# A change to a kernel

A Trainium2 kernel in raw Bass. Each change is traced through the code before it is run; then its result is given, and at the end why.

## The inputs

From the reference program:

~~~python
D_MODEL = 1024
BATCH = 1
SEQ = 512
DEPTH = 1
CTX_LEN = 256
GRID_W = 64
EPS = 1e-6
CHUNK = 128
A_GROUPS = 8
A_WIDTH = 1024
A_GROUP_DIM = A_WIDTH // A_GROUPS
N_HEADS = 16
N_KV_HEADS = 4
HEAD_DIM = 64
B_WIDTH = N_HEADS * HEAD_DIM
KV_WIDTH = N_KV_HEADS * HEAD_DIM
WINDOW = 128
BLOCK = 128
ROPE_BASE = 10000.0
N_EXPERTS = 16
CAPACITY_FACTOR = 2
D_EXPERT = 2048
OFF_U = 0
OFF_VA = OFF_U + A_WIDTH
OFF_Q = OFF_VA + A_WIDTH
OFF_K = OFF_Q + B_WIDTH
OFF_VB = OFF_K + KV_WIDTH
OFF_GATE = OFF_VB + KV_WIDTH
IN_COLS = OFF_GATE + 2 * D_MODEL
N_META = 16
N_DIR = 2
RWKV_HEADS = 8
RWKV_WIDTH = RWKV_HEADS * HEAD_DIM
DECAY_LORA = 64
ICL_LORA = 64
GATE_LORA = 160
LNX_EPS = 64e-5
ATTN_Q_HEADS = 8
ATTN_KV_HEADS = 2
ATTN_GROUP = ATTN_Q_HEADS // ATTN_KV_HEADS
ATTN_Q_WIDTH = ATTN_Q_HEADS * HEAD_DIM
ATTN_KV_WIDTH = ATTN_KV_HEADS * HEAD_DIM
Q_BLOCK = 128
ROPE_THETA = 10000.0
AXIS_DIM = HEAD_DIM // 2
AXIS_FREQS = AXIS_DIM // 2
D_FF = 4 * D_MODEL
NORM_EPS = 1e-6
def setup_inputs(seed=0):
    out = dict(first_inputs(seed))
    for name, value in second_inputs(seed + 1).items():
        if name != "x":
            out[name + "_2"] = value
    for name, value in third_inputs(seed + 2).items():
        if name != "x":
            out[name + "_3"] = value
    return out
def setup_inputs(seed=0):
    import zlib
    import numpy as np
    out = dict(_drawn_inputs(seed))
    spreads = {}
    factors = {'norm1_g': 2.829,
     'b_merge_gate': 8.0,
     'gmlp_ln_g': 4.497,
     'gmlp_ln_b': 8.0,
     'b_spatial': 8.0,
     'attn_sink': 64.0,
     'norm2_g': 3.139,
     'k_norm_g_2': 2.892,
     'pre_norm_3': 8.0,
     'post_norm_3': 8.0,
     'even_conv_b_3': 64.0,
     'ret_gn_3': 200.0,
     'q_a_norm_3': 8.0,
     'kv_a_norm_3': 8.0}
    for name, (base, spread) in spreads.items():
        noise = np.random.default_rng([zlib.crc32(name.encode()), seed]).standard_normal(out[name].shape)
        drawn = base * np.exp(spread * noise) if base else spread * noise
        out[name] = __import__('jax').numpy.asarray(drawn.astype(out[name].dtype))
    for name, factor in factors.items():
        out[name] = (out[name] * factor).astype(out[name].dtype)
    return out
~~~

## The kernel

This version passes the check below. Parts that the changes do not touch are left out, as marked.

~~~python
from contextlib import ExitStack, contextmanager
import numpy as np
import concourse.bass as bass
from concourse import mybir
ALU = mybir.AluOpType
ACT = mybir.ActivationFunctionType
AX = mybir.AxisListType
F32 = mybir.dt.float32
I32 = mybir.dt.int32
P = 128
D = 1024
KC = D // P
# ... lines 13 to 16 left out
SLOTS = 4
# ... lines 18 to 54 left out
    before = np.where(a[None] >= a[:, None], 0, neg)
    after = np.where(a[None] <= a[:, None], 0, neg)
    return [*grid_tables(), ("window", np.concatenate([before, np.zeros((P, P)), after, np.zeros((P, CTX))], 1)),
            ("late", np.concatenate([before, np.zeros((P, P + CTX))], 1)), ("iota", np.tile(np.arange(1, CAP + 1), (P, 1)))]
def second_constants():
    p, f = np.arange(P)[:, None] % LB, np.arange(LB)[None]
    before = [p < f, p > f]
# ... lines 62 to 84 left out
    at, where = 0, {}
# ... lines 86 to 97 left out
        self.sem, self.base, self.sent = sem, 0, 0
# ... lines 99 to 101 left out
    def at(self, n):
        return self.base + n
# ... lines 104 to 108 left out
        self.engine, self.count = engine, count
# ... lines 110 to 112 left out
class Core:
    def __init__(self, nc, ctx, dram):
# ... lines 115 to 119 left out
        self.slab = [self.slabs[:, i * self.slab_cols:(i + 1) * self.slab_cols] for i in range(7)]
# ... lines 121 to 127 left out
        self.work = sb("work", [P, 2300])
        self.psum = ctx.enter_context(nc.psum_tensor("banks", [P, BANKS * 512], F32))
        self.bank = [self.psum[:, 512 * i:512 * i + 512] for i in range(BANKS)]
# ... lines 131 to 175 left out
        at = self.pcols[name] + i
        return self.param[rows, at:at + 1]
    def use_params(self, which, at=0):
        first = at
# ... lines 180 to 209 left out
        self.slot, self.turn, self.before, last, turns = [], [], [], {}, [0] * slots
# ... lines 211 to 218 left out
    def issue_weights(self, engine, upto):
        limit = len(self.tiles) if self.weight_limit is None else self.weight_limit
        while self.issued < limit:
# ... lines 222 to 227 left out
            to = self.ring_tile(n)[:, 0:kc, 0:cw] if kc <= KC else self.deep_tile(n, kc)
# ... lines 229 to 238 left out
    def stage(self):
# ... lines 240 to 245 left out
class DenseStage:
    def __init__(self, core, jobs, banks=range(BANKS), before=(), lanes=(), loads=(), pool_too=False):
        self.pool_too, self.later = pool_too, 0
        self.core, self.banks, self.before, self.lanes, self.loads = core, list(banks), before, lanes, loads
        self.ready = {}
        self.emptied = {"act": core.read_act, "dve": core.read_dve}
        self.work, self.units, self.first = [], [], {}
# ... lines 253 to 272 left out
    def after(self, name, i, other, j, by=1):
        self.ready[self.first[name] + i] = [lambda pe, k: self.wait_evicted(pe, other, j + by * k)]
    def wait_evicted(self, engine, name, i):
        unit = self.units[self.first[name] + i]
        sem = self.emptied[unit["by"]]
        engine.wait_ge(sem.sem, sem.at(unit["nth"]))
    def tensor(self, pe):
        core = self.core
        at = 0
        for group, gs in self.work:
            kcs = sum(kc for _, _, kc, _ in group)
            for n, kk0, kc, cw in group:
                core.weight_ready(pe, n)
                w = core.ring_tile(n)
                for i, u in enumerate(gs):
# ... lines 288 to 291 left out
                    for k in range(kc):
# ... lines 293 to 296 left out
                        to = out if g == 1 else out[32 * (k % g):32 * (k % g) + 32]
# ... lines 298 to 304 left out
    def evictions(self, which, engine):
        core = self.core
        for group, gs in self.work:
            for t in range(len(group)):
                for u in gs:
                    if t == len(group) - 1:
                        if u["by"] == which:
# ... lines 312 to 315 left out
                            u["evict"](which, u["bank"][0:u["m"], 0:u["nn"]]).then_inc(self.emptied[which].sem, self.emptied[which].add(1))
# ... lines 317 to 320 left out
    def woven(self, name, engine, main):
# ... lines 322 to 325 left out
        lanes = [(skip + later, (step for side in sides for step in side.steps(name, engine))) for skip, sides in self.lanes]
        for i, _ in enumerate(main):
# ... lines 328 to 330 left out
        for _, lane in lanes:
            for _ in lane:
                pass
    def run(self):
        core = self.core
        with core.stage() as block:
            @block.tensor
            def _(pe):
                self.woven("pe", pe, self.tensor(pe))
            @block.sync
            def _(sp):
                for dst, src in self.loads:
                    sp.dma_start(dst, src).then_inc(core.loaded.sem, core.loaded.add(16))
                core.done = self.last_tile + 1
                core.issue_weights(sp, core.done)
                if self.transfers:
                    self.transfers(sp)
                if self.loads:
                    sp.wait_ge(core.loaded.sem, core.loaded.at(16 * len(self.loads)))
            @block.scalar
            def _(act):
                self.woven("act", act, self.evictions("act", act))
            @block.vector
            def _(dve):
                self.woven("dve", dve, self.evictions("dve", dve))
            if self.pool_too:
                @block.gpsimd
                def _(pool):
                    self.woven("pool", pool, self.units)
# ... lines 360 to 388 left out
def units_of(x, tokens, read, by="act", post=None, first=0):
    def groups_for(c0, cw):
        for c in range(0, cw, P):
            m = min(P, cw - c)
            for t0, t1 in splits_of(tokens):
                ch = first + (c0 + c) // P
                yield (m, t1 - t0, lambda w, k, kk, c=c, m=m, t0=t0, t1=t1: (w[:, k, c:c + m], x(kk)[:, t0:t1]), by,
                       lambda eng, ps, ch=ch, t0=t0, t1=t1: read(eng, ps, ch, t0, t1),
                       post and (post[0], lambda eng, ch=ch, t0=t0, t1=t1: post[1](eng, ch, t0, t1)))
    return groups_for
# ... lines 399 to 402 left out
class Norm(Side):
    def __init__(self, core, sems, x, kc, tokens, squares, out, gain, n, eps=1e-6, shift=None, square=None, post=None, banks=(0, 2, 6),
                 keep=None, root_at=32):
        self.parted = False
        self.core, self.s, self.x, self.kc, self.tokens, self.squares, self.out = core, core.side[sems], x, kc, tokens, squares, out
        self.gain, self.n, self.eps, self.shift, self.square, self.post = gain, n, eps, shift, square, post
        self.wide = min(4, kc) if kc != 3 else 2
        bank = lambda i: core.psum[:, 512 * i:]
        self.part, self.sums, self.spread = bank(banks[0])[:, 0:tokens], bank(banks[1]), bank(banks[2])[:, 0:tokens]
# ... lines 412 to 414 left out
        sem = self.s["shifted" if self.shift else "chunk"]
# ... lines 416 to 426 left out
        core, s, mm, tokens = self.core, self.s, self.core.nc.tensor.matmul, self.tokens
# ... lines 428 to 439 left out
        for i, (t0, m) in enumerate(token_tiles(tokens)):
# ... lines 441 to 444 left out
        core, s, mm, tokens = self.core, self.s, self.core.nc.tensor.matmul, self.tokens
        if not self.parted:
            pe.wait_ge(s["inverse"].sem, s["inverse"].at(1))
        for i, (t0, m) in enumerate(token_tiles(tokens)):
# ... lines 449 to 452 left out
    def act_sums(self, act):
        core, s, nc, tokens = self.core, self.s, self.core.nc, self.tokens
        if self.square == "act":
            for k in range(self.kc):
                self.x_ready(act, k)
                nc.scalar.activation(self.squares[:, k, 0:tokens], self.x[:, k, 0:tokens], ACT.Square).then_inc(s["squared"].sem, s["squared"].add(1))
        rows = slice(0, 32 * self.wide)
        act.wait_ge(s["summed"].sem, s["summed"].at(1))
        nc.scalar.copy(self.keep[rows], self.part[rows]).then_inc(s["kept"].sem, s["kept"].add(1))
# ... lines 462 to 480 left out
        core, s, nc, tokens = self.core, self.s, self.core.nc, self.tokens
# ... lines 482 to 503 left out
                self.post(k).then_inc(s["step"].sem, s["step"].add(1))
# ... lines 505 to 512 left out
class TwoNorms(Side):
    def __init__(self, core, sems, x, squares, gain_squared, gain, out, keeps, root, meta=None):
        self.core, self.s, self.x, self.squares, self.gain_squared, self.gain, self.out = core, core.side[sems], x, squares, gain_squared, gain, out
        self.keeps, self.meta = keeps, meta
        self.part, self.sums, self.second = core.bank[0:2], core.bank[2], core.bank[3]
        self.first, self.both, self.spread_meta = core.bank[5], core.bank[7], core.bank[6][:, SEQ - META:SEQ]
# ... lines 519 to 522 left out
        core, s, mm = self.core, self.s, self.core.nc.tensor.matmul
# ... lines 524 to 543 left out
        for to, r in ((self.both, self.r12), (self.first, self.r1)):
# ... lines 545 to 548 left out
    def act(self, act):
        core, s, nc = self.core, self.s, self.core.nc
        act.wait_ge(s["summed"].sem, s["summed"].at(1))
        nc.scalar.copy(self.keeps[0], self.part[0]).then_inc(s["kept"].sem, s["kept"].add(1))
# ... lines 553 to 559 left out
    def dve(self, dve):
        s, nc = self.s, self.core.nc
        step = Chain(dve, s["step"])
# ... lines 563 to 567 left out
        nc.vector.tensor_copy(self.keeps[1], self.part[1]).then_inc(s["shifted"].sem, s["shifted"].add(1))
# ... lines 569 to 598 left out
        self.core, self.s, self.x, self.gain, self.out = core, core.side[sems], x, gain, out
# ... lines 600 to 604 left out
        core, s, mm, ident = self.core, self.s, self.core.nc.tensor.matmul, self.core.c("common", "ident")
# ... lines 606 to 617 left out
class HeadNorm(Side):
    def __init__(self, core, sems, x, chunks, tokens, squares, keep, sel, pick, per, n, eps, gain, out, banks, root, first=None,
                 after=None, scale=None, floor=None):
        self.after, self.scale, self.floor = after, scale, floor
        self.core, self.s, self.x, self.chunks, self.tokens, self.squares, self.keep = core, core.side[sems], x, chunks, tokens, squares, keep
        self.sel, self.pick, self.per, self.n, self.eps, self.gain, self.out, self.root = sel, pick, per, n, eps, gain, out, root
        self.groups = [range(c, min(c + 4, chunks)) for c in range(0, chunks, 4)]
        bank = lambda i: core.psum[:, 512 * i:]
        self.part, self.sums, self.spread = bank(banks[0])[:, 0:tokens], bank(banks[1]), [bank(b)[:, 0:tokens] for b in banks[2:]]
        self.first = first
# ... lines 628 to 630 left out
        core, s, mm, tokens, per = self.core, self.s, self.core.nc.tensor.matmul, self.tokens, self.per
# ... lines 632 to 663 left out
    def act(self, act):
        core, s, nc, tokens = self.core, self.s, self.core.nc, self.tokens
        for i, cs in enumerate(self.groups):
# ... lines 667 to 674 left out
            nc.scalar.copy(self.keep[rows], self.part[rows]).then_inc(s["kept"].sem, s["kept"].add(1))
# ... lines 676 to 687 left out
        core, s, nc, tokens = self.core, self.s, self.core.nc, self.tokens
        for _ in self.groups:
# ... lines 690 to 699 left out
            ins.then_inc(s["step"].sem, s["step"].add(1))
            dve.wait_ge(s["step"].sem, s["step"].at(1))
        for at in roots:
# ... lines 703 to 715 left out
        self.core, self.s, self.x, self.chunks, self.tokens, self.sel, self.n = core, core.side[sems], x, chunks, tokens, sel, n
        self.sums = [core.psum[:, 512 * b:512 * b + tokens] for b in banks]
    def pe(self, pe):
        core, s = self.core, self.s
# ... lines 720 to 737 left out
class Rope(Side):
    def __init__(self, core, sems, x, chunks, tokens, rot, cos, sin, banks, tmp, first=None):
        self.core, self.s, self.x, self.chunks, self.tokens = core, core.side[sems], x, chunks, tokens
        self.rot, self.cos, self.sin, self.first = rot, cos, sin, first
        self.turned = [core.psum[:, 512 * b:512 * b + tokens] for b in banks]
        self.tmp = tmp
    def pe(self, pe):
        core, s = self.core, self.s
        for c in range(self.chunks):
            if self.first:
                self.first(pe, c)
            if c >= len(self.turned):
                pe.wait_ge(s["chunk"].sem, s["chunk"].at(c - len(self.turned) + 1))
# ... lines 751 to 757 left out
    def dve(self, dve):
        core, s, nc = self.core, self.s, self.core.nc
        step = Chain(dve, s["step"])
        n = self.tokens
        for c in range(self.chunks):
            x = self.x[:, c, 0:n]
            dve.wait_ge(s["spread"].sem, s["spread"].at(c + 1))
            nc.vector.tensor_tensor(self.tmp, self.turned[c % len(self.turned)], self.sin, ALU.mult).then_inc(s["chunk"].sem, s["chunk"].add(1))
# ... lines 766 to 773 left out
        for _ in range(self.n):
# ... lines 775 to 778 left out
        self.core, self.s, self.x, self.out, self.chunks, self.tokens, self.first = core, core.side[sems], x, out, chunks, tokens, first
        self.swapped = [core.psum[:, 512 * b:512 * b + tokens] for b in banks]
    def pe(self, pe):
        core, s = self.core, self.s
# ... lines 783 to 801 left out
def token_groups(x, tokens, c, cw, read, by, c0=0):
    for t in range(0, tokens, P):
        m = min(P, tokens - t)
        yield (m, cw, lambda w, k, kk, t=t, m=m: (x[:, kk, t:t + m], w[:, k, c:c + cw]), by,
               lambda eng, ps, t=t // P: read(eng, ps, t, c0))
def copy_to(core, dst):
    def read(eng, ps, ch, t0, t1):
        to = dst[0:ps.shape[0], ch, t0:t1]
        if eng == "act":
            return core.nc.scalar.copy(to, ps)
        return core.nc.vector.tensor_copy(to, ps)
    return read
def root(core, out, sums, n, eps):
    return core.nc.scalar.activation(out, sums, ACT.Sqrt, scale=1.0 / n, bias=core.eps[eps][0:out.shape[0]])
# ... lines 816 to 825 left out
        self.tensor, self.at = tensor, at
# ... lines 827 to 829 left out
def attention(core, pairs, scale, rows, probs, dv, base=0, gate=None, rest=None):
# ... lines 831 to 836 left out
        core.att[k] for k in ("s_ready", "s_read", "m_ready", "e_ready", "n_ready", "t_ready", "t_read", "o_ready", "o_read"))
    score = [core.psum[:, 1024 * h:1024 * (h + 1)] for h in range(2)]
    turned, result = core.psum[:, 4 * 512:7 * 512], core.bank[7]
    TAIL, R = 1024, 1280
    rest = probs if rest is None else [At(t, TAIL) for t in rest]
    with core.stage() as block:
        @block.tensor
        def _(pe):
# ... lines 845 to 886 left out
            def values(i):
# ... lines 888 to 892 left out
                def product(h, b):
                    v, kp = heads[h][4][b]
                    at = 512 * h + b * P if b < 4 else TAIL + P * h
                    to = out[64 * h:64 * h + 64, 0:m] if one_pass else out[:, P * h:P * h + m]
# ... lines 897 to 957 left out
        def _(act):
# ... lines 959 to 965 left out
            def copy_turned(i, h):
# ... lines 967 to 972 left out
                nc.scalar.copy(blocks(probs[i % 2]), blocks(turned)).then_inc(t_read.sem, t_read.add(1))
            def copy_rest(i):
# ... lines 975 to 985 left out
                nc.scalar.copy(rest[i % 2][:, a:b], turned[:, a:b]).then_inc(t_read.sem, t_read.add(1))
# ... lines 987 to 996 left out
class AdaTurn(Side):
    def __init__(self, core, rows, bank, at, evicted, slots):
        self.core, self.rows, self.bank, self.at, self.evicted, self.slots = core, rows, bank, at, evicted, slots
    def pe(self, pe):
        core, mm = self.core, self.core.nc.tensor.matmul
        i = 0
        for slot in range(self.slots):
            if slot in self.at:
# ... lines 1005 to 1008 left out
                last.then_inc(core.ada["turned"].sem, core.ada["turned"].add(1))
# ... lines 1010 to 1012 left out
        for _ in range(self.slots):
            yield
    dve = act
class ChannelMix(Side):
    def __init__(self, core, va, u, ws, bsB, mixed, consts, sums, square, banks, banks_free, u_ready, va_ready):
        self.banks_free = banks_free
        self.core, self.va, self.u, self.ws, self.bsB, self.mixed, self.consts, self.sums, self.square = core, va, u, ws, bsB, mixed, consts, sums, square
# ... lines 1020 to 1041 left out
    def act(self, act):
# ... lines 1043 to 1048 left out
        for t in range(4):
            act.wait_ge(m["centred"].sem, m["centred"].at(t + 1))
# ... lines 1051 to 1062 left out
    def dve(self, dve):
# ... lines 1064 to 1067 left out
        for t in range(4):
# ... lines 1069 to 1072 left out
            nc.vector.tensor_scalar(self.va[:, t, :], self.va[:, t, :], mean, None, ALU.subtract).then_inc(m["centred"].sem, m["centred"].add(1))
# ... lines 1074 to 1079 left out
        for t in range(4):
            dve.wait_ge(m["centred"].sem, m["centred"].at(4))
# ... lines 1082 to 1099 left out
def first_block(core):
    nc, dram = core.nc, core.dram
    X, H, S2, S3, S4, S5, S6 = [s[:, :].rearrange("p (k t) -> p k t", k=KC) for s in core.slab]
# ... lines 1103 to 1105 left out
    spare = core.ring[SLOTS - 1][:, :, :]
# ... lines 1107 to 1127 left out
    with core.stage() as block:
# ... lines 1129 to 1138 left out
        def _(pe):
# ... lines 1140 to 1157 left out
            mm.then_inc(core.ada["turned"].sem, core.ada["turned"].add(1))
# ... lines 1159 to 1171 left out
        def _(dve):
            for e, at in core.eps.items():
                nc.vector.memset(at, e)
            nc.vector.memset(core.work[:, 1536:1792], 0.0).then_inc(core.ada["cleared"].sem, core.ada["cleared"].add(1))
# ... lines 1176 to 1181 left out
            dve.wait_ge(core.ada["turned"].sem, core.ada["turned"].at(1))
# ... lines 1183 to 1194 left out
    q, u, yb = S5[:, :, 0:SEQ], S6[:, :, 0:SEQ], S5[:, :, 0:SEQ]
    va = flat[2][:, 0:4 * D].rearrange("p (t c) -> p t c", t=4)
    ga, gb = spare, S2[:, :, 0:SEQ]
# ... lines 1198 to 1200 left out
    of_h = lambda kk: h[:, kk, :]
    def kv_groups(c0, cw):
        for src, n, dst, to in ((h, SEQ, kT, vtok), (hc, CTX, kcT, vctx)):
            for c in range(2):
                yield (P, n, lambda w, k, kk, c=c, src=src, n=n: (w[:, k, c * P:(c + 1) * P], src[:, kk, 0:n]), "act",
                       lambda eng, ps, c=c, n=n, dst=dst: nc.scalar.copy(dst[:, c, 0:n], ps))
# ... lines 1207 to 1209 left out
    def ada_groups(i):
        def evict(eng, ps):
            if i >= 2:
                nc.scalar.wait_ge(core.ada["turned"].sem, core.ada["turned"].at(i - 1))
            return nc.scalar.copy(rows_b[:, i % 2, :], ps)
# ... lines 1215 to 1218 left out
    def gate_of(dst, at, wait=None):
        def evict(eng, ps, ch, t0, t1):
            if wait:
                wait(nc.scalar)
            return nc.scalar.activation(dst[:, ch, :], ps, ACT.Sigmoid, bias=bg[:, at + ch:at + ch + 1])
# ... lines 1224 to 1234 left out
    stage = DenseStage(core, jobs, banks=range(5), before=rest, loads=[(ws, dram["w_spatial"]), (bsB, dram["b_spatial"].partition_broadcast(P))])
    stage.ready = {0: [rest[0].ready], 6: [rest[1].ready]}
    rot = core.c("common", "rot16")
    rope_k = Rope(core, 2, kT, 2, SEQ, rot, cos, sin, (6, 7), core.work[:, 0:512], first=lambda pe, c: stage.wait_evicted(pe, "kv", c))
    swap_k = Exchange(core, 4, kT, kS, 2, SEQ, (6, 7), lambda pe, c: pe.wait_ge(rope_k.s["step"].sem, rope_k.s["step"].at(2 * c + 2)))
    def context_keys(pe, c):
        stage.wait_evicted(pe, "kv", 6 + c)
        pe.wait_ge(swap_k.s["chunk"].sem, swap_k.s["chunk"].at(2))
    swap_c = Exchange(core, 5, kcT, kcS, 2, CTX, (6, 7), context_keys)
    def queries(pe, c):
        stage.wait_evicted(pe, f"q{c // 4}", c % 4)
        pe.wait_ge(swap_c.s["chunk"].sem, swap_c.s["chunk"].at(2))
    rope_q = Rope(core, 3, q, KC, SEQ, rot, cos, sin, (6, 7), core.work[:, 0:512], first=queries)
    channel = ChannelMix(core, va, u, ws, bsB, mixed, core.work[:, 512:1536], sums, core.rstd[:, 0:512], (6, 7),
                         lambda pe: pe.wait_ge(rope_q.s["chunk"].sem, rope_q.s["chunk"].at(KC)),
                         lambda dve, g: stage.wait_evicted(dve, f"u{g // 4}", g % 4), lambda dve, t: stage.wait_evicted(dve, "va1", t))
    at = {stage.first[f"ada{4 + i}"] + 1: i for i in range(8)}
    ada = AdaTurn(core, lambda i: rows_b[:, i % 2, :], core.bank[5], at, lambda pe, i: stage.wait_evicted(pe, f"ada{4 + i}", 0), len(stage.units))
# ... lines 1253 to 1283 left out
    raw = [core.work[:, 1024 * i:1024 * (i + 1)].rearrange("p (k t) -> p k t", k=2) for i in range(2)]
# ... lines 1285 to 1288 left out
    def gated(dve, p):
        return nc.vector.tensor_tensor(both(ga, p), raw[p % 2], both(ga, p), ALU.mult)
    def joined(dve, p):
        step(nc.vector.tensor_tensor(raw[p % 2], raw[p % 2], both(gb, p), ALU.mult))
        return nc.vector.tensor_tensor(both(ga, p), both(ga, p), raw[p % 2], ALU.add)
    def added(dve, p):
# ... lines 1295 to 1300 left out
    wo = SevenProducts(core, "wo", act_of(ga), SEQ, flat[1], Carve(flat[6]), to_raw, added, "dve",
                       ready=lambda dve: pb.pair_done(dve, 3), x_ready=lambda pe, k: pb.pair_done(pe, k // 2),
                       behind=lambda act, p: router.square(act, p))
# ... lines 1304 to 1310 left out
    stage = SevenStage(core, [pa, pb, wo], banks=range(5), lanes=[(8, [inputs]), (48, [router])],
# ... lines 1312 to 1338 left out
class Router(Side):
# ... lines 1340 to 1351 left out
    def square(self, act, p):
        s = self.s["squared"]
        pair = lambda t: t[:, 2 * p:2 * p + 2, :]
        return self.core.nc.scalar.activation(pair(self.squares), pair(self.x), ACT.Square).then_inc(s.sem, s.add(1))
# ... lines 1356 to 1401 left out
    def act(self, act):
        core, nc, s = self.core, self.core.nc, self.s
        act.wait_ge(s["summed"].sem, s["summed"].at(1))
        nc.scalar.copy(self.partial, self.raw).then_inc(s["kept"].sem, s["kept"].add(1))
        act.wait_ge(s["summed"].sem, s["summed"].at(2))
        nc.scalar.copy(self.keep, self.part).then_inc(s["kept"].sem, s["kept"].add(1))
# ... lines 1408 to 1444 left out
def experts(core, x, xtok, rank, aff, iota, gain, shift):
# ... lines 1446 to 1470 left out
    with core.stage() as block:
# ... lines 1472 to 1479 left out
        def _(pe):
            mm = nc.tensor.matmul
            def gather(i, halves=range(2)):
                pe.wait_ge(moe["picked"].sem, moe["picked"].at(2 * i + 1))
                for half in halves:
# ... lines 1485 to 1490 left out
                    for c in range(4):
                        ch = 4 * half + c
# ... lines 1493 to 1502 left out
            def combine(i):
                pe.wait_ge(moe["result_read"].sem, moe["result_read"].at(2 * i + 2))
                pe.wait_ge(moe["spread_read"].sem, moe["spread_read"].at(i + 1))
                for ch in range(KC):
                    g = KC * i + ch
                    if g >= 2:
                        pe.wait_ge(moe["added"].sem, moe["added"].at(g - 1))
# ... lines 1510 to 1532 left out
            def turn(e, f):
# ... lines 1534 to 1539 left out
                last.then_inc(moe["turned"].sem, moe["turned"].add(1))
# ... lines 1541 to 1569 left out
        def _(act):
# ... lines 1571 to 1583 left out
            def keep_turned(e, f):
                act.wait_ge(moe["turned"].sem, moe["turned"].at(2 * e + f + 1))
# ... lines 1586 to 1601 left out
            for ch in range(KC):
                act.wait_ge(moe["added"].sem, moe["added"].at(KC * (PAIRS - 1) + ch + 1))
                nc.scalar.activation(squares[:, ch, :], x[:, ch, :], ACT.Square)
        @block.vector
        def _(dve):
# ... lines 1607 to 1623 left out
            def hidden(e, f):
                dve.wait_ge(used.sem, tile(e, 4 * f + 4))
                dve.wait_ge(moe["silu"].sem, moe["silu"].at(2 * e + f + 1))
                if 2 * e + f >= 1:
                    dve.wait_ge(moe["turned"].sem, moe["turned"].at(2 * e + f))
# ... lines 1629 to 1635 left out
            def add(i):
                for ch in range(KC):
                    dve.wait_ge(moe["comb_full"].sem, moe["comb_full"].at(KC * i + ch + 1))
                    if i >= 1:
                        dve.wait_ge(moe["added"].sem, moe["added"].at(KC * (i - 1) + ch + 1))
                    nc.vector.scalar_tensor_tensor(out=x[:, ch, :], in0=CB[ch % 2][:, :], scalar=core.mod[:, 40 + ch, 0:1], in1=x[:, ch, :],
                                                   op0=ALU.mult, op1=ALU.add).then_inc(moe["added"].sem, moe["added"].add(1))
# ... lines 1643 to 1707 left out
class Gates(Side):
# ... lines 1709 to 1722 left out
    def act(self, act):
# ... lines 1724 to 1727 left out
        nc.scalar.activation(z[0:32, 7, :], z[0:32, 7, :], ACT.Sigmoid).then_inc(s["squared"].sem, s["squared"].add(1))
# ... lines 1729 to 1736 left out
def second_block(core):
    nc, dram = core.nc, core.dram
    X, H, S2, S3, S4, S5, S6 = [s.rearrange("p (k t) -> p k t", k=KC) for s in core.slab]
    spare = core.ring[SLOTS - 1][:, :, :]
    T = TOK2
    halves = splits_of(T)
    of_h = lambda kk: H[:, kk, :]
    small, gains = core.small, core.gains
    raw, z = [S2, S3], [S4, S5]
# ... lines 1746 to 1767 left out
    gates = Gates(core, 1, S5, gw, g, T, gates_shifted)
# ... lines 1769 to 1778 left out
    def after_gates(pe):
        pe.wait_ge(gates.s["chunk"].sem, gates.s["chunk"].at(8))
# ... lines 1781 to 1796 left out
    def factor_inputs(what, engine):
        chunk = lambda n: engine.wait_ge(shifted.sem, shifted.at(3 * (n + 1)))
        if what == "gates":
            engine.wait_ge(core.loaded.sem, core.loaded.at(16 * len(loads)))
            engine.wait_ge(gates.s["squared"].sem, gates.s["squared"].at(1))
# ... lines 1802 to 1817 left out
    def used_weights(name, engine):
        if name == "dve":
            engine.wait_ge(gates.s["chunk"].sem, gates.s["chunk"].at(8))
        if name == "pool":
            engine.wait_ge(core.weight_used.sem, core.named["rwkv_k"][0][2][0][0] + 1)
    ahead_of_tiles.place_free = used_weights
    DenseStage(core, [("rwkv_gates", units_of(of_h, T, keep_raw, post=("dve", shift), first=12)),
                      ("rwkv_k", units_of(of_h, T, keep_raw, post=("dve", shift), first=4)),
                      ("rwkv_r", units_of(of_h, T, keep_raw, post=("dve", shift))),
                      ("rwkv_v", units_of(of_h, T, keep_raw, post=("dve", shift), first=8))],
               banks=range(4), before=[norms], loads=loads, lanes=[(1, [first]), (10, [gates, unit_keys]), (16, [ahead_of_tiles])], pool_too=True).run()
    core.place("grid", grid_tables(), core.area)
    def ahead(sp):
        sp.dma_start(core.area[:, 0:2 * TOK2], dram["grid"]).then_inc(core.loaded.sem, core.loaded.add(16))
        core.weight_limit = None
        core.issue_weights(sp, core.done)
        sp.wait_ge(core.loaded.sem, core.loaded.at(16))
    recurrence(core, pieces, streams, [factors_of(pieces[p], p - 1, 7) for p in range(1, 4)], ahead)
    ya, yb = S5[:, 0:4], S2[:, 0:4]
    q, k, ks = S2[:, 0:4], S2[:, 4:5], S2[:, 5:6]
    v = core.slab[3][:, 0:5 * P].rearrange("p (t c) -> p t c", t=5)
    ga, gb = S4, S6
    def kv_groups(c0, cw):
        for a, b in halves:
# ... lines 1842 to 1852 stand in the diff
        step = Chain(dve, outputs.s["step"])
        step(nc.vector.scalar_tensor_tensor(out=y[:, c, :], in0=y[:, c, :], scalar=core.col("lnx_b", c), in1=bonus[:, c, :], op0=ALU.add, op1=ALU.add))
        step(nc.vector.tensor_tensor(ya[:, c, :], y[:, c, :], g[:, c, :], ALU.mult))
    centred = Centre(core, 2, y, 4, T, core.c("common", "head"), 64, (3, 6))
    outputs = HeadNorm(core, 3, y, 4, T, S5[:, 4:8], core.rstd[:, :], core.c("common", "halves32"), core.c("common", "pick8"), 2, 64, 64e-5,
                       lambda c: core.col("lnx_g", c), y, (3, 5, 6), small[:, 0:50],
                       first=lambda act, c: act.wait_ge(centred.s["chunk"].sem, centred.s["chunk"].at(c + 1)), after=gated_output)
    qk = S2[:, 0:5]
    normed = HeadNorm(core, 1, qk, 5, T, core.slab[3][:, 640:640 + 5 * T].rearrange("p (c t) -> p c t", c=5), core.rstd[:, :],
                      core.c("common", "halves32"), core.c("common", "pick8"), 2, 64, 1e-6, lambda c: core.col("qg" if c < 4 else "kg", 0), qk,
                      (3, 5, 6), small[:, 0:50])
    turned = Rope(core, 4, qk, 5, T, core.c("common", "rot16"), core.c("grid", "cos"), core.c("grid", "sin"), (3, 6), core.work[:, 0:T])
    other = Exchange(core, 5, k, ks, 1, T, (3,), lambda pe, c: pe.wait_ge(turned.s["step"].sem, turned.s["step"].at(2 * 5)))
    def outputs_first(side, last, n):
        pe_steps = side.pe
        def steps(pe):
            pe.wait_ge(last.s["chunk"].sem, last.s["chunk"].at(n))
            yield from pe_steps(pe)
# ... lines 1871 to 1883 stand in the diff
        for t0 in range(0, T, P):
            mq = min(P, T - t0)
            heads = []
            for h in range(2):
                rows = slice(64 * h, 64 * h + 64)
                keys = k if h == kv else ks
                query = q[rows, j, t0:t0 + mq]
                segs = [([(query, keys[rows, 0, 0:SEQ])], 0, SEQ), ([(query, keys[rows, 0, SEQ:T])], SEQ, META)]
                blocks = [(v[0:min(P, T - b * P), b, kv * 64:kv * 64 + 64], min(P, T - b * P)) for b in range(5)]
                heads.append((segs, 0, T, None, blocks, None))
            pairs.append((mq, heads, yb[:, j, t0:t0 + mq]))
    attention(core, pairs, 64 ** -0.5, [core.slab[3][:, 640 + 2 * T * i:640 + 2 * T * (i + 1)] for i in range(2)],
              [core.slab[3][:, 640 + 4 * T:640 + 4 * T + 1408], core.slab[5][:, 4 * T:4 * T + 1408]], 64)
    def joined(eng, ps, ch, t0, t1):
        nc.vector.tensor_tensor(gb[:, ch, t0:t1], ps, gb[:, ch, t0:t1], ALU.mult).then_inc(core.dve_step.sem, core.dve_step.add(1))
# ... lines 1899 to 1911 stand in the diff
        nc.scalar.activation(to, to, ACT.Relu).then_inc(core.act_step.sem, core.act_step.add(1))
        act.wait_ge(core.act_step.sem, core.act_step.at(core.act_step.sent))
        return nc.scalar.activation(to, to, ACT.Square)
    p3 = core.use_params("p3")
    consts = third_constants()
    core.place("third", consts, core.area)
    where = core.work[:, 0:SEQ]
    loads = [(p3, dram["p3"]), (core.area[:, 0:columns(consts)[1]], dram["third"]), (where.bitcast(I32), dram["positions"].partition_broadcast(P))]
    normed = Norm(core, 0, X, KC, T, S3, H, lambda c: core.col("ffn_g", c), D)
    flat = Carve(spare[:, :, :].rearrange("p k c -> p (k c)"))
    normed_h = core.side[0]["chunk"]
    up = SevenProducts(core, "ff1", lambda k, a, b: H[:, 4 * k:4 * k + 4, a:b], T, core.slab[6], flat, lambda p: hidden[:, 2 * p:2 * p + 2, :],
                       relu_squared, ready=lambda dve: dve.wait_ge(normed_h.sem, normed_h.at(KC)))
    ring4 = spare[:, :, :].rearrange("p k c -> p (k c)")[:, 0:15 * T // 2].rearrange("p (k t) -> p k t", k=15)
    down = DeepProducts(core, "ff2", hidden, T, X, S6, H, ring4, core.rstd[:, 0:T // 2], Carve(core.work), up)
    SevenStage(core, [up, down], before=[normed], loads=loads, lanes=[(10, [Angles(core, 1, where, core.work[:, SEQ:2 * SEQ], len(loads))])]).run()
class SevenStage(DenseStage):
    def __init__(self, core, parts, before=(), lanes=(), loads=(), banks=range(BANKS)):
        self.core, self.parts, self.before, self.lanes, self.loads, self.pool_too = core, parts, before, lanes, loads, False
        self.last_tile = parts[-1].last_tile
        self.transfers, self.later = None, 1
        uses, done = [], {}
        for part in parts:
            done = part.follow(done, uses, [core.bank[b] for b in banks])
    def tensor(self, pe):
        for i, part in enumerate(self.parts):
            yield from part.pe(pe, self.before if i == 0 else ())
    def evictions(self, which, engine):
        for part in self.parts:
            yield from part.act(engine) if which == "act" else part.dve(engine)
class SevenProducts:
    ORDER = (4, 1, 6, 7, 2, 5, 3)
    READ = {4: "held", 1: "copied", 6: "u2", 7: "u3", 2: "out11", 5: "out22", 3: "out12"}
    def __init__(self, core, name, x, tokens, sums, scratch, out, post=None, by="act", ready=None, x_ready=None, plain=True, behind=None, sums_of=None):
        self.core, self.name, self.out, self.post, self.by, self.plain = core, name, out, post, by, int(plain)
        self.behind, self.sums_of = behind, sums_of
        self.next_sums, self.sums_made = None, False
        self.gate, self.late, self.hands_on, self.place_free = None, None, False, lambda engine, p: None
        self.ready = ready or (lambda dve: None)
        self.x_ready = x_ready or (lambda pe, k: None)
        self.halves = [(0, tokens // 2), (tokens // 2, tokens)]
        self.pairs = []
        for _, cw, group in core.named[name]:
            n, _, kc, _ = group[0]
            w = core.ring_tile(n) if kc <= KC else core.deep_tile(n, kc)
            h = kc // 2
            for c in range(0, cw, 2 * P):
                A = [[w[:, h * k:h * k + h, c + P * i:c + P * i + P] for k in range(2)] for i in range(2)]
                self.pairs.append((n, c == 0, c + 2 * P == cw, A))
# ... lines 1961 to 1967 stand in the diff
        self.next_sums, other.sums_made = other, True
    def gate_with(self, gate, late=None):
        self.gate, self.late = gate, late
        if late:
            late.hands_on = True
    def gated(self, dve, p):
        if p < 0 and self.late:
            self.late.gated(dve, self.late.count + p)
        elif p >= 0:
            self.after(dve, "rows", p + 1)
            self.gate(dve, p)
    def follow(self, done, uses, banks):
        self.base = {k: done.get(k, 0) for k in self.core.seven}
        n = self.halves[0][1]
        at = len(uses)
        steps = [("plain", i) for i in range(4 * self.plain)] + [(p, which) for p in range(self.plain, self.count) for which in self.ORDER]
        self.bank, self.free = {}, {}
        for i, use in enumerate(steps):
            self.bank[use] = banks[(at + i) % len(banks)][:, 0:n]
            self.free[use] = uses[at + i - len(banks)] if at + i >= len(banks) else None
            uses.append(("plain_read", self.base["plain_read"] + use[1] + 1) if use[0] == "plain" else
                        (self.READ[use[1]], self.base[self.READ[use[1]]] + use[0] - self.plain + 1))
        new, finals = self.count - self.plain, sum(pair[2] for pair in self.pairs[self.plain:])
        totals = {k: new for k in ("copied", "held", "out11", "out12", "out21", "out22", "u2", "u3", "first", "second", "third", "fourth")}
        totals.update(product=7 * new - finals, sums=0 if self.sums_of else 1, plain=4 * self.plain, plain_read=4 * self.plain, rows=self.count if self.post else 0)
        return {k: self.base[k] + totals.get(k, 0) for k in self.base}
    def after(self, engine, name, n):
        s = self.core.seven[name]
        engine.wait_ge(s.sem, s.at(self.base[name] + n))
# ... lines 1997 to 1999 left out
    def product_done(self, engine, p, which):
# ... lines 2001 to 2003 left out
        else:
            before = sum(7 - pair[2] for pair in self.pairs[self.plain:p])
            self.after(engine, "product", before + self.ORDER.index(which) + 1)
# ... lines 2007 to 2013 left out
    def to(self, p, i, j):
        a, b = self.halves[j]
        return self.out(p)[:, i, a:b]
    def pe(self, pe, before):
        core, mm, h = self.core, self.core.nc.tensor.matmul, self.h
        T1, T2, T3, T4 = self.T
        def free(use):
            if self.free[use]:
                name, n = self.free[use]
                pe.wait_ge(core.seven[name].sem, core.seven[name].at(n))
# ... lines 2024 to 2177 left out
class DeepProducts:
# ... lines 2179 to 2211 left out
    def pe(self, pe, before):
        core, s, mm = self.core, self.core.deep, self.core.nc.tensor.matmul
        after = lambda name, n: pe.wait_ge(s[name].sem, s[name].at(n))
# ... lines 2215 to 2248 left out
    def dve(self, dve):
# ... lines 2250 to 2278 left out
        for i, (q, t, tile, A) in enumerate(self.tiles):
            X = lambda a, b: self.out[:, 2 * q + a, self.halves[b][0]:self.halves[b][1]]
# ... lines 2281 to 2326 left out
class Carve:
    def __init__(self, region):
        self.region, self.at = region, 0
    def __call__(self, n):
        self.at += n
        assert self.at <= self.region.shape[1]
        return self.region[:, self.at - n:self.at]
# ... lines 2334 to 2371 left out
class RwkvPlan:
    def __init__(self, pieces, streams):
        free = list(range(streams))
# ... lines 2375 to 2403 left out
class Factors(Side):
# ... lines 2405 to 2482 left out
    def dve(self, dve):
        core, w, p, nc, r, T = self.core, self.w, self.p, self.core.nc, self.core.rwkv, TOK2
        tt, icl, t1, t2, goes_on = nc.vector.tensor_tensor, self.icl, self.t1, self.t2, self.goes_on
# ... lines 2486 to 2539 left out
def recurrence(core, pieces, streams, factors, ahead):
    nc, ident, eye64 = core.nc, core.c("common", "ident"), core.c("common", "eye64")
    head = core.c("common", "head")
    T, L, LAST = TOK2, len(LEVELS), NBLK - 1
# ... lines 2544 to 2574 left out
    def run(name, engine, tiles, scan):
        in_turn([*(tiles(st, plan.start[i], plan.jobs[i]) for i, st in enumerate(streams)),
                 in_rounds([(at, scan(p, w)) for p, (at, w) in enumerate(zip(scan_at, pieces))]),
                 in_rounds([(at, f.steps(name, engine)) for at, f in zip(pre_at, factors)])])
# ... lines 2579 to 2581 left out
    with core.stage() as block:
# ... lines 2583 to 2588 left out
        def _(pe):
            mm = nc.tensor.matmul
            def scan(p, w):
                for c in range(1, LAST + 1):
# ... lines 2593 to 2601 left out
                    for n, b in enumerate(outputs_of(c)):
                        before = [(0, b - 1)] * (b > 0) + [(1, b + 1)] * (b < LAST)
# ... lines 2604 to 2609 left out
            def tiles(st, start, jobs):
                yield from idle_until(0, start)
                for i, parts in enumerate(jobs):
# ... lines 2613 to 2640 left out
                    if last_piece(parts):
                        pe.wait_ge(r["ready"].sem, r["ready"].at(last_piece(parts)))
# ... lines 2643 to 2649 left out
                    if last_piece(parts):
                        pe.wait_ge(r["values"].sem, r["values"].at(last_piece(parts)))
# ... lines 2652 to 2693 left out
                    for k in range(12):
                        for c in cs:
                            for h in range(2):
                                to = st.AB[half[h], c, :]
# ... lines 2698 to 2712 left out
        def _(act):
# ... lines 2714 to 2716 left out
            def tiles(st, start, jobs):
                yield from idle_until(0, start)
                for i, parts in enumerate(jobs):
# ... lines 2720 to 2745 left out
                    if last_piece(parts) >= 2:
                        act.wait_ge(r["states"].sem, r["states"].at(LAST * (last_piece(parts) - 1)))
# ... lines 2748 to 2759 left out
        def _(pool):
# ... lines 2761 to 2764 left out
            def tiles(st, start, jobs):
                yield from idle_until(0, start)
                for i, parts in enumerate(jobs):
                    W = P
                    yield
                    if last_piece(parts):
                        pool.wait_ge(r["ready"].sem, r["ready"].at(last_piece(parts)))
# ... lines 2772 to 2882 left out
class Angles(Side):
# ... lines 2884 to 2896 left out
    def dve(self, dve):
# ... lines 2898 to 2905 left out
        for to, ahead in ((self.sin, 0.0), (self.cos, 0.25)):
# ... lines 2907 to 2920 left out
            nc.vector.tensor_scalar(to, to, 3.1415925, -3.1415925, ALU.min, ALU.max).then_inc(self.s["step"].sem, self.s["step"].add(1))
# ... lines 2922 to 2926 left out
def third_block(core, out):
# ... lines 2928 to 2930 left out
    H, S2, S3, S4, S5, S6 = [s[:, :, 0:SEQ] for s in slabs[1:]]
    spare = core.ring[SLOTS - 1][:, :, :]
# ... lines 2933 to 2936 left out
    of_h = lambda kk: H[:, kk, :]
# ... lines 2938 to 2941 left out
    in_halves = lambda t: lambda k, a, b: t[:, 4 * k:4 * k + 4, a:b]
# ... lines 2943 to 2958 left out
    scratch = Carve(flat[5])
    qk3 = SevenProducts(core, "qk3", in_halves(H), SEQ, flat[4], scratch, lambda p: two(qk, p), ready=lambda dve: dve.wait_ge(normed_h.sem, normed_h.at(KC)))
    cc = SevenProducts(core, "cc", in_halves(H), SEQ, flat[4], scratch, lambda p: two(u, p), plain=False, sums_of=qk3)
    rotated.first = lambda pe, c: qk3.pair_done(pe, c // 2)
    SevenStage(core, [qk3, cc], banks=range(5), before=[norms],
               lanes=[(1, [FirstNorm(norms, lambda k: core.col("final2", k))]), (16, [rotated])]).run()
# ... lines 2965 to 2967 left out
    normed = HeadNorm(core, 1, R, KC, SEQ, S2, flat[5][:, 0:SEQ], core.c("common", "ones")[:, 0:32], core.c("common", "pick4"), 1, P, 1e-6,
                      lambda k: core.col("gn", k), R, (3, 4, 5, 6), core.small[:, 0:32])
    gated = core.side[5]["step"]
    scratch = Carve(flat[5][:, SEQ:])
    def silu(act, p):
        return nc.scalar.activation(two(u, p), two(u, p), ACT.Silu)
    def gate_conv(dve, p):
        nc.vector.tensor_tensor(two(conv, p), two(conv, p), two(u, p), ALU.mult).then_inc(gated.sem, gated.add(1))
    def gate_retention(dve, p):
        dve.wait_ge(normed.s["chunk"].sem, normed.s["chunk"].at(2 * p + 2))
        nc.vector.tensor_tensor(two(R, p), two(R, p), two(u, p), ALU.mult).then_inc(gated.sem, gated.add(1))
    def times_conv(dve, p):
        dve.wait_ge(gated.sem, gated.at(p + 1))
# ... lines 2981 to 2988 left out
    for i, part in enumerate((gret, cb)):
        part.place_free = lambda engine, p, i=i: engine.wait_ge(gated.sem, gated.at(4 * i + p + 1))
# ... lines 2991 to 2993 left out
    def added(y, squares, i):
        return Norm(core, 0, y, KC, SEQ, squares, y, lambda k: core.col("post", KC * i + k), D,
                    post=lambda k: nc.vector.tensor_tensor(x[:, k, :], x[:, k, :], y[:, k, :], ALU.add))
# ... lines 2997 to 3001 left out
    cq, ckv, kr, gate = S2[:, 0:3], S2[:, 3:5], S2[:, 5:6], spare
# ... lines 3003 to 3006 left out
    scratch = Carve(flat[5])
    latent = SevenProducts(core, "latent", in_halves(H), SEQ, flat[4], scratch, lambda p: two(S2, p),
                           ready=lambda dve: dve.wait_ge(normed_h.sem, normed_h.at(KC)))
    gates = SevenProducts(core, "gate3", in_halves(H), SEQ, flat[4], scratch, lambda p: two(gate, p),
# ... lines 3011 to 3017 left out
    def qb_groups(c0, cw):
        for h in range(2):
            yield (P, SEQ, lambda w, k, kk, at=P * h: (w[:, k, at:at + P], cq[:, kk, :]), "act",
                   lambda eng, ps, h=c0 // 192 + h: nc.scalar.copy(qn[:, h, :], ps))
        yield (P, SEQ, lambda w, k, kk: (w[:, k, 2 * P:3 * P], cq[:, kk, :]), "act",
               lambda eng, ps, j=c0 // 384: nc.scalar.copy(qr[:, j, :], ps))
    def kvb_groups(c0, cw):
        for h in range(2):
            yield (P, SEQ, lambda w, k, kk, h=h: (w[:, k, 256 * h:256 * h + P], ckv[:, kk, :]), "act",
                   lambda eng, ps, h=c0 // 256 + h: nc.scalar.copy(kn[:, h, :], ps))
# ... lines 3028 to 3030 left out
    stage = DenseStage(core, [("qb", qb_groups), ("kvb", kvb_groups)], banks=range(6), lanes=[(12, [turn])])
    turn.first = lambda pe, j: stage.wait_evicted(pe, "qb", 3 * j + 2)
# ... lines 3033 to 3043 left out
    attention(core, pairs, 192 ** -0.5, [core.slab[2][:, 1024 * i:1024 * (i + 1)] for i in range(2)],
              [core.work[:, 0:1280], core.slab[4][:, 4 * TOK2:4 * TOK2 + 1280]], P,
              gate=lambda i: gate[:, 2 * (i // 4):2 * (i // 4) + 2, (i % 4) * P:(i % 4 + 1) * P])
# ... lines 3047 to 3194 left out
def expert_tiles(x):
    wide = lambda w: w.reshape(EXPERTS, 2, 4, P, 2, D).transpose(0, 4, 1, 3, 2, 5)
    gate, up = wide(x["w_exp_gate"][0]), wide(x["w_exp_up"][0])
# ... lines 3198 to 3217 left out
def kernel(**inputs):
# ... lines 3219 to 3222 left out
    dram = {k: nc.dram_tensor(f"in_{k}", a.shape, mybir.dt.from_np(a.dtype), kind="ExternalInput").ap() for k, a in arrays.items()}
# ... lines 3224 to 3227 left out
~~~

## The check

Each version is built for the chip and then run in the instruction-level simulator with its race detector on. The run must end, and the outputs must be finite and agree with the reference within bounds. A version can fail by a data race, a semaphore race, a deadlock, NaN or inf, wrong values, a read of memory that it has not written, or a refusal by the build. The simulator fills memory that was never written with NaN and refuses most reads of bytes that still belong to an earlier tile. The race detector takes semaphore waits and drains, with what follows from them, as order. Queue order serves between TensorE's matmuls and transposes, except in the row-tile case below; on another engine it does not order a compute instruction's write after an earlier compute instruction's read, whatever the distance. It also counts as data races, when nothing orders them, two engines on one PSUM bank and 32-partition quadrant, reads included; two matmuls from different row tiles of one tiling mode into one bank and quadrant; and two Pool instructions in which different Q7 cores both read or both write the same 16 partitions, the cores being counted from each operand's start partition. A wait on an engine's compute instruction covers its earlier compute instructions. Most reads of SBUF or PSUM bytes last written under another tensor's name are refused, padding included.

## Change 1, to the kernel above

~~~diff
--- before.py
+++ after.py
@@ -1842,11 +1842,6 @@
             yield (P, b - a, lambda w, kc, kk, a=a, b=b: (w[:, kc, 0:P], H[:, kk, a:b]), "act",
                    lambda eng, ps, a=a, b=b: nc.scalar.copy(k[:, 0, a:b], ps))
         yield from token_groups(H, T, P, P, lambda eng, ps, t, c0: nc.vector.tensor_copy(v[0:ps.shape[0], t, :], ps), "dve")
-    def gate_to(to, i):
-        def evict(eng, ps, ch, t0, t1):
-            nc.scalar.wait_ge(outputs.s["step"].sem, outputs.s["step"].at(2 * 4))
-            return nc.scalar.activation(to[:, ch, t0:t1], ps, ACT.Sigmoid)
-        return units_of(of_h, T, evict, first=4 * i)
     again = NormAgain(core, 0, X, small[:, 32:48], lambda k: core.col("mix_g", k), H)
     y, bonus = S4[:, 0:4], S5[:, 0:4]
     def gated_output(dve, c):
@@ -1871,13 +1866,23 @@
         side.pe = steps
     outputs_first(centred, again, KC)
     outputs_first(outputs, centred, 4)
-    outputs_first(normed, outputs, 4)
-    stage = DenseStage(core, [("q2", units_of(of_h, T, copy_to(core, q))), ("kv2", kv_groups), ("gb21", gate_to(gb, 1)), ("ga21", gate_to(ga, 1)),
-                              ("gb20", gate_to(gb, 0)), ("ga20", gate_to(ga, 0))], banks=range(3), before=[again],
-                       lanes=[(0, [centred, outputs, normed, turned, other])])
-    normed.first = lambda act, c: stage.wait_evicted(act, *(("q2", 2 * c + 1) if c < 4 else ("kv2", 1)))
+    DenseStage(core, [("q2", units_of(of_h, T, copy_to(core, q))), ("kv2", kv_groups)], banks=(0, 1, 2, 7), before=[again],
+               lanes=[(0, [centred, outputs])]).run()
     turned.first = lambda pe, c: pe.wait_ge(normed.s["chunk"].sem, normed.s["chunk"].at(5))
-    stage.run()
+    free, pair_of = Carve(spare[:, :, :].rearrange("p k c -> p (k c)")), lambda t, c: t[:, c:c + 2, :]
+    scratch = Carve(core.work[:, T:])
+    input_sums = [*(free(2 * T) for _ in range(3)), core.slab[2][:, 6 * T:8 * T]]
+    in_halves = lambda k, a, b: H[:, 4 * k:4 * k + 4, a:b]
+    def gate(name, to, i, **how):
+        at = lambda p: pair_of(to, 4 * i + 2 * p)
+        return SevenProducts(core, f"{name}{i}", in_halves, T, input_sums, scratch, at,
+                             lambda act, p: nc.scalar.activation(at(p), at(p), ACT.Sigmoid), **how)
+    scratch = Carve(core.work[:, T:])
+    gates = [gate("gb2", gb, 1)]
+    for name, to, i in (("ga2", ga, 1), ("gb2", gb, 0), ("ga2", ga, 0)):
+        scratch = Carve(core.work[:, T:])
+        gates.append(gate(name, to, i, plain=False, sums_of=gates[0]))
+    SevenStage(core, gates, banks=(0, 1, 2, 4, 7), lanes=[(2, [normed, turned, other])]).run()
     pairs = []
     for j in range(4):
         kv = j // 2
@@ -1899,13 +1904,11 @@
         nc.vector.wait_ge(core.dve_step.sem, core.dve_step.at(core.dve_step.sent))
         return nc.vector.tensor_tensor(ga[:, ch, t0:t1], ga[:, ch, t0:t1], gb[:, ch, t0:t1], ALU.add)
     gated = lambda eng, ps, ch, t0, t1: nc.vector.tensor_tensor(ga[:, ch, t0:t1], ps, ga[:, ch, t0:t1], ALU.mult)
-    add = lambda eng, ps, ch, t0, t1: nc.vector.tensor_tensor(X[:, ch, t0:t1], ps, X[:, ch, t0:t1], ALU.add)
-    square_to = lambda to: ("act", lambda act, ch, t0, t1: nc.scalar.activation(to[:, ch, t0:t1], X[:, ch, t0:t1], ACT.Square))
-    stage = DenseStage(core, [("pa2", units_of(lambda kk: ya[:, kk, :], T, gated, "dve")), ("pb2", units_of(lambda kk: yb[:, kk, :], T, joined, "dve")),
-                              ("wo2", units_of(lambda kk: ga[:, kk, :], T, add, "dve", square_to(S3)))])
-    stage.after("wo2", 0, "pb2", 0, 2)
-    stage.after("wo2", 1, "pb2", 1, 2)
-    stage.run()
+    DenseStage(core, [("pa2", units_of(lambda kk: ya[:, kk, :], T, gated, "dve")), ("pb2", units_of(lambda kk: yb[:, kk, :], T, joined, "dve"))]).run()
+    raw = [pair_of(S2, 2 * i) for i in range(2)]
+    added = lambda dve, p: nc.vector.tensor_tensor(pair_of(X, 2 * p), raw[p % 2], pair_of(X, 2 * p), ALU.add)
+    SevenStage(core, [SevenProducts(core, "wo2", lambda k, a, b: ga[:, 4 * k:4 * k + 4, a:b], T, core.slab[5], Carve(core.slab[6]), lambda p: raw[p % 2],
+                                    added, "dve", behind=lambda act, p: nc.scalar.activation(pair_of(S3, 2 * p), pair_of(X, 2 * p), ACT.Square))]).run()
     hidden = core.slabs[:, 2 * core.slab_cols:6 * core.slab_cols].rearrange("p (k t) -> p k t", k=4 * KC)
     def relu_squared(act, p):
         to = hidden[:, 2 * p:2 * p + 2, :]
@@ -1961,7 +1964,8 @@
         self.h = h
         self.B = [[x(k, a, b) for a, b in self.halves] for k in range(2)]
         n = tokens // 2
-        self.T = [sums[:, h * n * i:h * n * (i + 1)].rearrange("p (k t) -> p k t", k=h) for i in range(4)]
+        parts = sums if isinstance(sums, list) else [sums[:, h * n * i:h * n * (i + 1)] for i in range(4)]
+        self.T = [part.rearrange("p (k t) -> p k t", k=h) for part in parts]
         self.s1, self.u2, self.u3 = ([scratch(n) for _ in range(2)] for _ in range(3))
         self.count, self.last_tile = len(self.pairs), self.pairs[-1][0]
     def sums_before(self, other):
~~~

### Trace

1. The diff, hunk by hunk.
- Hunk 1 removes `gate_to`. With it goes the ScalarE wait `outputs.s["step"].at(2 * 4)` before each write of `ga` (S4) or `gb` (S6).
- Hunk 2 removes `outputs_first(normed, outputs, 4)` and `normed.first`, and splits one stage in two. A DenseStage runs q2 and kv2 on banks 0, 1, 2, 7 with the lane `[centred, outputs]`. A SevenStage runs four SevenProducts (gb21, ga21, gb20, ga20) on banks 0, 1, 2, 4, 7 with the lane `[normed, turned, other]`. New buffers are `input_sums` (three pieces of `spare`, one of `slab[2][:, 6T:8T]`) and `scratch` in `core.work[:, T:]`.
- Hunk 3 moves wo2 into its own SevenStage. It uses sums in `slab[5]`, scratch in `slab[6]`, `raw` in S2 chunks 0 to 3, and squares into S3. The two `stage.after` calls go.
- Hunk 4 lets `sums` be a list of four parts.

2. The value of T. The keys are split as `keys[rows, 0, 0:SEQ]` and `keys[rows, 0, SEQ:T]`, the second of length META. With N_META = 16, T = 512 + 16 = 528. The five value blocks agree: 4 × 128 + 16. A half is `n = tokens // 2` = 264.

3. PSUM views of the sides. HeadNorm has `bank = lambda i: core.psum[:, 512 * i:]` and `self.part = bank(banks[0])[:, 0:tokens]`. Rope, Centre and Exchange use `core.psum[:, 512 * b:512 * b + tokens]`. With 528 tokens, a view from bank 3 covers columns 1536 to 2063. Bank 4 starts at 2048, so columns 0 to 15 of bank 4 belong to the view. A view from bank 6 covers 3072 to 3599. Bank 7 starts at 3584, so columns 0 to 15 of bank 7 belong to it. The sides with `(3, 6)`, `(3, 5, 6)` and `(3,)` therefore occupy banks 3, 4, 5, 6 and 7, which accounts for `banks=range(3)` in the removed stage.

4. The new DenseStage and bank 7. Does a side touch bank 7 while the main work does? `centred` has banks `(3, 6)` and four chunks, with `self.sums` over both banks. `outputs` has `self.spread = [bank(6)[:, 0:528]]`. Both views reach bank 7, on 128 partitions. The main work is q2 with 4 chunks × 2 splits = 8 units (the removed `("q2", 2 * c + 1)` confirms two per chunk), then kv2 with 2 + 5 = 7 units. The line that assigns banks to units is left out. With 15 units over a list of four banks, bank 7 is used. In rotation these are units 3, 7 and 11. Units 3 and 7 are evicted by ScalarE (`copy_to`, `by="act"`). Unit 11 is a token group evicted by `nc.vector.tensor_copy`.

5. Order between the two users of bank 7. The lane starts at skip 0 and `woven` advances it between steps of the main generator. On TensorE, the matmuls of unit 3 and `centred`'s matmul for tokens 512 to 527 are both 128-row products, and queue order serves between them. The readers are on other engines. ScalarE's copy of unit 3 reads `u["bank"][0:128, 0:nn]` from column 0, which includes columns 0 to 15. The printed waits on the side's TensorE path are `last.s["chunk"].at(n)` from `outputs_first`, naming `again` and `centred`. None names `core.read_act` or `core.read_dve`. Centre is built with no hook into the stage, and `outputs.first` waits only on `centred.s["chunk"]`. In the other direction, the stage's bank-free wait can rest only on `self.emptied`, the counters of its own evictions. So a side matmul into bank 7 is unordered against ScalarE's read of unit 3. A unit's matmul into bank 7 is also unordered against VectorE's read of the side's view. The Trainium skill, page "PSUM — Partial Sum Buffer", states that two engines on one bank and quadrant collide even at different addresses. Here the bytes overlap as well, and this is a data race.

6. Could incidental waits close it? `centred` starts on TensorE after `again` chunk 8, which q2's first unit also waits for through `before=[again]`, so both run in the same window. The bodies of `Centre.pe` and `Centre.dve` are left out. For order to hold, every side access to bank 7 would have to be chained both after one eviction and before the next unit's first matmul, for three units. No printed line supplies that chain.

7. The gate SevenStage and banks 4 and 7. In `follow`, `self.bank[use] = banks[(at + i) % 5][:, 0:264]`. For gb21 the four plain steps take banks 0, 1, 2, 4. Pair 1 takes 7, 0, 1, 2, 4, 7, 0. The last part continues the rotation up to use 4 + 7 + 3 × 14 = 53. `free` waits only on `core.seven` counters. `normed.part` and `turned.turned[0]` reach bank 4, while `normed.spread` and `turned.turned[1]` reach bank 7. Rope's VectorE line reads `self.turned[c % 2]` after `s["spread"].at(c + 1)` only, while TensorE writes products into banks 4 and 7. The same race appears here on two banks, one stage later.

8. The removed waits. The gate wait, `normed.first`, `outputs_first(normed, ...)` and the two `stage.after` calls each now cross a `core.stage()` boundary. The body of `stage` is left out, so its ordering is taken from the printed use of separate stages only. `normed` with `first=None` is a default of the constructor.

9. SBUF sizes. Each sums part is h × n = 4 × 264 = 1056 = 2T, matching `free(2 * T)`. Three parts take 3168 columns of `spare`, below the 15T/2 = 3960 that `ring4` takes from it. `slab[2][:, 6T:8T]` is chunks 6 and 7, clear of q (0 to 3), k (4) and ks (5). Scratch takes 6 × 264 = 1584 from column 528, ending at 2112 ≤ 2300, and it is clear of Rope's `core.work[:, 0:T]`. Whether the ring slot `spare` is kept free of weight tiles here is decided in lines left out.

10. wo2. The sums take 4 × 1056 = 4224 = 8T, all of `slab[5]`, where `ya` was last read in the previous stage. Scratch in `slab[6]` overwrites `gb`, also finished. `raw[p % 2]` is written at pair 2 after `added` read it at pair 0. The guard for that reuse lies in the left-out SevenProducts bodies, and `added` itself has SBUF operands legal on VectorE. `core.named["wo2"]` is an existing weight name, as are gb21 to ga20. No side runs in this stage, so all eight banks are its own.

11. Weighing. The build faces no printed obstacle: the names exist and the Carve asserts hold. The first new stage puts q2 units in bank 7 while the 528-wide views from bank 6 write and read its first 16 columns, with no printed wait between them. That fault should be met first. The gate stage repeats it on banks 4 and 7. Wrong values would follow from the overlap, but the detector should stop on the unordered PSUM access before that. The forecast is a data race on bank 7.

Verdict before the run: it fails with a data race (chance of passing: 5 in 100).

### Result

The version failed with a data race.

~~~text
PsumBankConflict: PSUM bank conflict (core 0): PE WRITE(banks) and the earlier DVE READ(banks) both use PSUM bank 7, partitions 0-31, and nothing orders them: the earlier instruction is DVE instruction #1396 and engine PE is only synchronized with DVE instructions through #1395.
Prior Instruction I-15621 : DVE TensorScalarPtr wait:S[side2_summed]>=4 out=[dt.float32@slabs_set+17424:[[29568, 128], [1, 528]]] in=[dt.float32@banks_set+3072:[[4096, 128], [1, 528]], -0.015625, dt.float32@slabs_set+17424:[[29568, 128], [1, 528]]] op0=AluOpType.mult reverse0=False op1=AluOpType.add reverse1=False apply_transpose=False is_tensor_scalar_addr=False is_scalar_tensor_tensor=True is_tensor_tensor_scan=False negate_second_output=False  update:S[side2_chunk]++1
Current Instruction I-15392 :  PE Matmult out=[dt.float32@banks_set+3584:[[4096, 128], [1, 264]]] in=[dt.float32@slabs_set+4488:[[29568, 128], [1, 264]], dt.float32@ring0_set+128:[[4096, 128], [1, 128]]] start_tensor_calc=True stop_tensor_calc=False tile_size=(128, 128) tile_position=(0, 0) 
~~~

## Trying a fix

Step 5 found the first-stage fault and step 7 its repeat. The message's `PE WRITE` is the 264-column matmul at column 3584, the start of bank 7. The `DVE READ` is of side 2, `centred`, whose 528 columns from 3072 reach that bank; PE is synchronized only through #1395, the read is #1396.

~~~diff
--- before.py
+++ after.py
@@ -1867,7 +1867,10 @@
     outputs_first(centred, again, KC)
     outputs_first(outputs, centred, 4)
-    DenseStage(core, [("q2", units_of(of_h, T, copy_to(core, q))), ("kv2", kv_groups)], banks=(0, 1, 2, 7), before=[again],
-               lanes=[(0, [centred, outputs])]).run()
+    outputs_first(normed, outputs, 4)
+    stage = DenseStage(core, [("q2", units_of(of_h, T, copy_to(core, q))), ("kv2", kv_groups)], banks=range(3), before=[again],
+                       lanes=[(0, [centred, outputs, normed, turned, other])])
+    normed.first = lambda act, c: stage.wait_evicted(act, *(("q2", 2 * c + 1) if c < 4 else ("kv2", 1)))
     turned.first = lambda pe, c: pe.wait_ge(normed.s["chunk"].sem, normed.s["chunk"].at(5))
+    stage.run()
     free, pair_of = Carve(spare[:, :, :].rearrange("p k c -> p (k c)")), lambda t, c: t[:, c:c + 2, :]
     scratch = Carve(core.work[:, T:])
@@ -1883,5 +1886,5 @@
         scratch = Carve(core.work[:, T:])
         gates.append(gate(name, to, i, plain=False, sums_of=gates[0]))
-    SevenStage(core, gates, banks=(0, 1, 2, 4, 7), lanes=[(2, [normed, turned, other])]).run()
+    SevenStage(core, gates, banks=(0, 1, 2, 4, 7)).run()
     pairs = []
     for j in range(4):
~~~

The dense stage keeps to banks 0 to 2 while the sides hold 3 to 7, with the waits that the passing kernel had. The gate products then meet no side on banks 4 and 7 and keep their rotation of five. The risk is in what the first fault hid: gate parts that share `scratch`, the use of `spare`, and `raw[p % 2]` in wo2 written again before `added` has read it. Those guards are unprinted, so the odds are moderate. Chance of passing: 64 in 100.

The patched version passed the check.

The run confirms that the patched version meets no unordered PSUM access; it was not run on a chip. The patch cures the fault: the lane's sides and the units share no bank in the dense stage, and the gate stage has no side. It gives up the dense stage's fourth bank and the overlap of `normed`, `turned` and `other` with the gate products, and puts that part of the old lane back. The second hunk was not tested alone, so the gate stage's race is not proven.

## Why change 1 failed

The rule is in the Trainium skill, "PSUM — Partial Sum Buffer": two engines on one bank and 32-partition quadrant at once collide, reads included, so an order must stand between them. By that page a chip raises `PSUM_COLLISION`, and colliding reads return wrong data, when the two overlap in time. Before the change `banks=range(3)` kept the units away from every bank that the printed 528-column views of the lane's sides reach.

The trace in hindsight. Steps 3 and 5 decided it and hold: the first gives the spill into bank 7, the second the pair that the run reported, a unit's matmul against VectorE's read of the side's view.

Step 4 assumed rotation over the banks, whose line is left out. The operands of I-15392 fit unit 3: 4488 = 4224 + 264 is the second half of H chunk 0, and the weights start at column 128. Step 6 rested on the left-out Centre bodies, and the message settles that no wait chain closes this pair.

Steps 9 and 10 rested on left-out lines for `spare` and the reuse of `raw`. The patched version keeps both, so the simulator accepts them. Of step 8, it keeps the stage boundary before the gates and before wo2, but puts back `normed.first` and `outputs_first(normed, outputs, 4)`. The race of step 7 was not run alone.

To carry over. When a change gives a stage more PSUM banks, compute start plus width for every view used by the sides in its lanes. A 528-column fp32 view from bank b also holds 16 columns of bank b + 1, so in the view's quadrants that bank needs an order between its two users wherever they are on different engines.
